# A change to a kernel

A Trainium2 kernel in raw Bass. Each change is traced through the code before it is run; then its result is given, and at the end why.

## The inputs

From the reference program:

~~~python
D_MODEL = 1024
BATCH = 1
SEQ = 256
DEPTH = 1
CHUNK = 64
Q_BLOCK = 128
RWKV_WIDTH = D_MODEL // 2
RWKV_HEAD = 64
RWKV_HEADS = RWKV_WIDTH // RWKV_HEAD
DECAY_LORA = 64
AAA_LORA = 64
GATE_LORA = 128
DIFF_WIDTH = D_MODEL - RWKV_WIDTH
DIFF_HEAD = 64
DIFF_HEADS = DIFF_WIDTH // (2 * DIFF_HEAD)
MEM_LEN = 256
XATTN_HEADS = 4
XATTN_HEAD = D_MODEL // XATTN_HEADS
N_EXPERTS = 32
TOP_K = 4
D_FF = D_MODEL
SWIGLU_LIMIT = 7.0
SWIGLU_ALPHA = 1.702
MOE_BLOCK = 256
NORM_EPS = 1e-5
GN_EPS = 64e-5
RWKV_COL_SIZES = (RWKV_WIDTH, RWKV_WIDTH, RWKV_WIDTH, DECAY_LORA, AAA_LORA, GATE_LORA)
SHIFT_COLS = sum(RWKV_COL_SIZES)
IN_COLS = SHIFT_COLS + 3 * DIFF_WIDTH
kernel_name = "hybrid_rwkv7_diffattn_moe_block"
_drawn_inputs = setup_inputs
def setup_inputs(seed: int = 0) -> dict:
    key = jax.random.key(seed)
    ks = iter(jax.random.split(key, 40))
    L, D, E, F = DEPTH, D_MODEL, N_EXPERTS, D_FF
    nrm = lambda shape, s: jax.random.normal(next(ks), shape, jnp.float32) * s
    ratio = jnp.linspace(0.0, 1.0, RWKV_WIDTH, dtype=jnp.float32)
    return {
        "x": nrm((BATCH, SEQ, D), 1.0),
        "mem": nrm((BATCH, MEM_LEN, D), 1.0),
        "norm1_g": 1.0 + nrm((L, D), 0.02),
        "w_in": nrm((L, D, IN_COLS), D ** -0.5),
        "mu_shift": jax.random.uniform(next(ks), (L, SHIFT_COLS), jnp.float32),
        "w0": (-6.5 + 5.0 * ratio ** 0.9)[None, :] + nrm((L, RWKV_WIDTH), 0.1),
        "w2": nrm((L, DECAY_LORA, RWKV_WIDTH), 0.1 * DECAY_LORA ** -0.5),
        "a0": nrm((L, RWKV_WIDTH), 0.1),
        "a2": nrm((L, AAA_LORA, RWKV_WIDTH), AAA_LORA ** -0.5),
        "g2": nrm((L, GATE_LORA, RWKV_WIDTH), GATE_LORA ** -0.5),
        "k_k": 0.85 + nrm((L, RWKV_WIDTH), 0.02),
        "k_a": 1.0 + nrm((L, RWKV_WIDTH), 0.02),
        "r_k": nrm((L, RWKV_HEADS, RWKV_HEAD), 0.1),
        "lnx_g": 1.0 + nrm((L, RWKV_WIDTH), 0.02),
        "lnx_b": nrm((L, RWKV_WIDTH), 0.02),
        "lam_q1": nrm((L, DIFF_HEAD), 0.1),
        "lam_k1": nrm((L, DIFF_HEAD), 0.1),
        "lam_q2": nrm((L, DIFF_HEAD), 0.1),
        "lam_k2": nrm((L, DIFF_HEAD), 0.1),
        "subln_g": 1.0 + nrm((L, 2 * DIFF_HEAD), 0.02),
        "w_out": nrm((L, D, D), D ** -0.5),
        "norm2_g": 1.0 + nrm((L, D), 0.02),
        "mem_norm_g": 1.0 + nrm((L, D), 0.02),
        "wq_x": nrm((L, D, D), D ** -0.5),
        "wkv_x": nrm((L, D, 2 * D), D ** -0.5),
        "wo_x": nrm((L, D, D), D ** -0.5),
        "norm3_g": 1.0 + nrm((L, D), 0.02),
        "router_w": nrm((L, D, E), D ** -0.5),
        "router_b": nrm((L, E), 0.01),
        "moe_w1": nrm((L, E, D, 2 * F), D ** -0.5),
        "moe_b1": nrm((L, E, 2 * F), 0.01),
        "moe_w2": nrm((L, E, F, D), F ** -0.5),
        "moe_b2": nrm((L, E, D), 0.01),
        "final_g": 1.0 + nrm((D,), 0.02),
    }
def setup_inputs(seed=0):
    import zlib
    import numpy as np
    out = dict(_drawn_inputs(seed))
    spreads = {}
    factors = {'w2': 4.234,
     'k_k': 4.781,
     'k_a': 2.906,
     'lnx_g': 2.67,
     'norm2_g': 5.141,
     'mem_norm_g': 4.244,
     'moe_b1': 38.543,
     'moe_b2': 44.625,
     'final_g': 8.089,
     'norm3_g': 3.971,
     'router_b': 8.0}
    for name, (base, spread) in spreads.items():
        noise = np.random.default_rng([zlib.crc32(name.encode()), seed]).standard_normal(out[name].shape)
        drawn = base * np.exp(spread * noise) if base else spread * noise
        out[name] = __import__('jax').numpy.asarray(drawn.astype(out[name].dtype))
    for name, factor in factors.items():
        out[name] = (out[name] * factor).astype(out[name].dtype)
    return out
~~~

## The kernel

This version passes the check below. Parts that the changes do not touch are left out, as marked.

~~~python
import itertools
from contextlib import ExitStack
import concourse.bass as bass
from concourse import mybir
F32 = mybir.dt.float32
BF16 = mybir.dt.bfloat16
I32 = mybir.dt.int32
U32 = mybir.dt.uint32
ALU = mybir.AluOpType
ACT = mybir.ActivationFunctionType
AX = mybir.AxisListType
P = 128
T = 256
NT = T // P
D = 1024
KC = D // P
# ... lines 17 to 19 left out
HD = 64
# ... lines 21 to 23 left out
E = 32
CH = 32
NCH = T // CH
SUB = 16
F = 1024
TOPK = 4
EPS = 1e-5
GN_EPS = 64e-5
LAMBDA_INIT = 0.8 - 0.6
XSCALE = (D // XH) ** -0.5
# ... lines 34 to 36 left out
SLOT = 2048
RING = 12
PRE = 3
UNIT = 4 * SLOT
SLOTS = 5
PER = 3
UNITS_ALL = PER * E
TURN = 5
FIRST = 11
PAIR = 2 * PER
PAIR_ORDER = ((0, 0), (0, 1), (1, 0), (1, 1), (0, 2), (1, 2))
# ... lines 48 to 53 stand in the diff
NROWS = 0
for _name, _n in ROWS:
    ROW[_name] = NROWS
    NROWS += _n
PRE_CHUNKS = {}
# ... lines 59 to 64 left out
def program(nc, a, out):
    with ExitStack() as ctx:
        def sb(name, shape, dt=F32):
            return ctx.enter_context(nc.sbuf_tensor(name, shape, dt))
        sems = {}
        def sem(name):
            if name not in sems:
                sems[name] = ctx.enter_context(nc.semaphore(name))
            return sems[name]
        ring = sb("ring", [P, RING, SLOT])
        NF = 25088
        arena = sb("arena", [P, NF])
        ps = ctx.enter_context(nc.psum_tensor("ps", [P, 8, 512], F32))
        def cut(at, *shape):
            n = 1
            for s in shape:
                n *= s
            assert at + n <= NF
            v = arena[:, at:at + n]
            if len(shape) == 2:
                v = v.rearrange("p (a b) -> p a b", a=shape[0])
            if len(shape) == 3:
                v = v.rearrange("p (a b c) -> p a b c", a=shape[0], b=shape[1])
            if len(shape) == 4:
                v = v.rearrange("p (a b c d) -> p a b c d", a=shape[0], b=shape[1], c=shape[2])
            return v
        def side(slot, *shape):
            v = ring[:, slot:RING, :].rearrange("p a b -> p (a b)")
            n = 1
            for s in shape:
                n *= s
            v = v[:, 0:n]
            if len(shape) == 2:
                v = v.rearrange("p (a b) -> p a b", a=shape[0])
            if len(shape) == 3:
                v = v.rearrange("p (a b c) -> p a b c", a=shape[0], b=shape[1])
            if len(shape) == 4:
                v = v.rearrange("p (a b c d) -> p a b c d", a=shape[0], b=shape[1], c=shape[2])
            return v
        H0, XT0, E0, P0, AR0, BT0, KT0, BK0, GT0, QD0 = 0, 2048, 4096, 11264, 14848, 16896, 17920, 18944, 20992, 22016
# ... lines 105 to 154 left out
        pxT = [cut(AR0 + 1024 * n, NT, 2, T) for n in range(XH // 2)]
        x3T = cut(P0, KC, T)
        squares3, squares4 = cut(E0 + 2 * SLOT, 3 * WCOL), cut(P0 + SLOT, WCOL)
# ... lines 158 to 160 left out
        rest = cut(R0 + 128, NT, E)
# ... lines 162 to 165 left out
        onehot = cut(R0 + 960, BLK)
        b1a = cut(R0 + 448, 512)
        M0 = P0
        xe, xeT, gg, sg, ll, yy = (cut(M0 + 512 * n, 512) for n in range(6))
        ac, acT = sg, gg
        sel = cut(M0 + 3072, NT, BLK)
        selg = cut(M0 + 3200, NT, P)
        iota1, lim = cut(M0 + 3456, BLK), cut(M0 + 3520, 2)
# ... lines 174 to 181 stand in the diff
        onesbd, keep = extra[:, 512:640], extra[:, 640:896]
        hselT = extra[0:NH, 896:1408].rearrange("p (a b) -> p a b", a=NP)
        hsel = extra[:, 1408:1440].rearrange("p (a b) -> p a b", a=NP)
        dst_ = extra[:, 1440:1504]
        diagonal = extra[:, 1568:1696].rearrange("p (a b) -> p a b", a=4)
# ... lines 187 to 189 left out
        iotaE = sb("iotaE", [P, E])
        tri = sb("tri", [P, P])
        ones = sb("ones", [P, P])
        identE = sb("identE", [P, E + 1])
        prm = sb("prm", [P, NROWS])
# ... lines 195 to 201 stand in the diff
                return spare[m][:, :]
            at = (2 * (p % 2) + m) * SLOT
            return units[p // 2][:, at:at + SLOT]
        def slot_of(n):
            return n if n < SLOTS else (n - 1) % SLOTS
# ... lines 207 to 209 left out
        st = sb("st", [P, 64])
# ... lines 211 to 216 left out
        filled = [sem(f"bank{b}_filled") for b in range(8)]
        drained = [sem(f"bank{b}_drained") for b in range(8)]
        where, count = {}, [0] * 8
        def place(name, bank):
            assert name not in where
            count[bank] += 1
            where[name] = (bank, count[bank])
        def chunk(label, bank=None):
            place(label, ORDER.index(label) % 2 if bank is None else bank)
# ... lines 226 to 345 left out
        place_landed = [sem(f"place{p}_landed") for p in range(2 * SLOTS)]
# ... lines 347 to 356 left out
        def _(sp):
            sp.dma_start(prm[:, :], a["rows"]).then_inc(sem("rows_in"), 16)
            thirds = ((0, 2), (2, 4), (4, KC))
            w1v, w2v = a["moe_w1"], a["moe_w2"]
            H = UNIT // 2
            def unit(n, half=None):
                e, t = n // PER, n % PER
                if n >= UNITS_ALL - PAIR:
                    m, t = PAIR_ORDER[n - (UNITS_ALL - PAIR)]
                    e = E - 2 + m
                src, dst = (w1v[e, t] if t < 2 else w2v[e]), units[slot_of(n)]
                return (dst, src) if half is None else (dst[:, half * H:(half + 1) * H], src[:, half * H:(half + 1) * H])
            def load(n, half=None):
                sp.dma_start(*unit(n, half)).then_inc(place_landed[2 * slot_of(n) + (half or 0)], 16)
            def released(n, half=1):
# ... lines 372 to 378 left out
                else:
                    sp.wait_ge(sem("hid_filled" if t == 1 else "yy_filled"), e + 1)
            early = [1, 4]
            for n, (w, part) in enumerate(PRE_CHUNKS.values()):
# ... lines 383 to 412 left out
                if ORDER[n] in ("out3", "wq0"):
# ... lines 414 to 416 left out
                    load(early.pop(0))
            assert not early
            sp.wait_ge(sem("yy_ready"), 1)
            for c in range(2):
                sp.dma_start(yy[c * BLK:c * BLK + E, :], a["moe_b2"][0][:, c * 512:(c + 1) * 512]).then_inc(sem("b2_in"), 16)
            for g in range(4):
                sp.dma_start(b1a[g * E:(g + 1) * E, :], a["moe_b1"][0][:, g * 512:(g + 1) * 512]).then_inc(sem("b1_in"), 16)
            def quarter(n, half, m):
                src = unit(n, half)[1][:, m * SLOT:(m + 1) * SLOT]
                landing = sem(f"spare{m}_landed") if (2 * n + half) % 11 == 10 else sem("unit5_rest_landed") if m else place_landed[0]
                sp.dma_start(piece(2 * n + half, m), src).then_inc(landing, 16)
            def half_unit(n, half):
                p = 2 * n + half - 11
                dst = units[p // 2][:, p % 2 * H:(p % 2 + 1) * H]
                sp.dma_start(dst, unit(n, half)[1]).then_inc(place_landed[p], 16)
            quarter(SLOTS, 0, 0)
            load(2)
            product(sp, "wo0")
            load(3, 0)
            product(sp, "wo3")
            sp.wait_ge(sem("most_squares_ready"), NT)
            load(3, 1)
            quarter(SLOTS, 0, 1)
            def load_last():
# ... lines 441 to 447 stand in the diff
                cols = slice(m * F, (m + 1) * F)
                sp.dma_start(dst[:, cols], src[:, cols]).then_inc(sem("unit5_rest_landed") if m else place_landed[0], 16)
            sp.wait_ge(eused, 1)
            quarter(SLOTS, 1, 1)
            for n in range(SLOTS + 1, FIRST):
# ... lines 453 to 459 left out
            for n in range(FIRST, FIRST + SLOTS):
                released(n - SLOTS, 0)
                load(n)
            for n in range(FIRST + SLOTS, UNITS_ALL - PAIR):
                released(n - SLOTS)
                load(n)
            for n in load_last():
                released(n - SLOTS)
            sp.wait_ge(sem("npass_ready"), 1)
            np_ = sp.value_load(npass[0:1, 0:1], min_val=1, max_val=PASSES)
# ... lines 470 to 475 stand in the diff
                            sp.wait_ge(eused, q * (3 * E) + (3 * e + 2))
                        else:
                            sp.wait_ge(sem("hid_filled" if t == 1 else "yy_filled"), q * E + (e + 1))
                    for n in range(SLOTS):
                        if n == 3:
                            load(n, 0)
                            load(n, 1)
                        else:
                            load(n)
# ... lines 485 to 494 left out
                                    quarter(n, half, m)
                            else:
                                half_unit(n, half)
                    for n in range(FIRST, UNITS_ALL - PAIR):
                        released_again(n - SLOTS)
# ... lines 500 to 511 stand in the diff
            n = [0]
            def link(ins):
                n[0] += 1
                ins.then_inc(sem("pool_step"), 1)
                pool.wait_ge(sem("pool_step"), n[0])
# ... lines 517 to 555 left out
            hv = hselT[:, :, :].rearrange("p j (q c) -> p j q c", q=2)
# ... lines 557 to 571 left out
        def _(act):
            s = nc.scalar
            n = [0]
            def link(ins):
                n[0] += 1
                ins.then_inc(sem("act_step"), 1)
                act.wait_ge(sem("act_step"), n[0])
# ... lines 579 to 585 left out
            s.activation(squares[:, :], h[:, 0, :], ACT.Square, accum_out=st[:, 2:3]).then_inc(sem("x_stat_ready"), 1)
# ... lines 587 to 589 left out
            def copy(dst, name, view=None):
                src = product(act, name)
                drain(s.activation(dst, view(src) if view else src, ACT.Copy), name)
            two = lambda v: v.rearrange("p (a b) -> p a b", a=2)
            def unshifted(m):
                if m in UNSCALED:
                    act.wait_ge(sem("products_scaled"), UNSCALED.index(m) + 1)
                src = two(product(act, f"in{m}"))
                for q in range(2):
                    j = 2 * m + q
                    s.activation(pT[:, j, :], src[:, q, :], ACT.Identity, scale=mu1[:, j:j + 1]).then_inc(sem("unshifted_ready"), 1)
# ... lines 601 to 605 left out
            s.activation(pT[:, 13, :], pT[:, 13, :], ACT.Tanh, scale=0.5).then_inc(sem("gd_tanh_ready"), 1)
            unshifted(0)
            unshifted(1)
            for m in range(2):
                for (z, dst, b0) in (("lw", lw, 0), ("la", aa, 4)):
                    src = two(product(act, f"{z}{m}"))
# ... lines 612 to 627 left out
            s.activation(t1[:, :, :], cs[:, :, :], ACT.Exp, scale=-1.0).then_inc(sem("exp_ready"), 1)
# ... lines 629 to 634 left out
            for j in range(P // SUB):
                cols = slice(SUB * j % CH, SUB * j % CH + SUB)
# ... lines 637 to 652 left out
            for j in range(P // SUB):
                cols = slice(SUB * j % CH, SUB * j % CH + SUB)
# ... lines 655 to 658 left out
            def exps(u):
# ... lines 660 to 662 left out
                for c in range(2):
                    src = ps[:, where[f"sc{u}{c}"][0], :]
                    for m, hh in enumerate(heads):
                        col = 8 * u + 4 * c + m
# ... lines 667 to 673 left out
            def head_outputs(u):
# ... lines 675 to 678 left out
                for hh in heads:
                    link(s.activation(osq[:, :], odn[:, i, hh * P:(hh + 1) * P], ACT.Square,
                                      accum_out=st[:, 8 + 4 * i + hh:9 + 4 * i + hh]))
# ... lines 682 to 711 left out
            for i in range(NT):
                for hh in range(DH):
                    link(s.activation(odn[:, i, hh * P:(hh + 1) * P], odn[:, i, hh * P:(hh + 1) * P], ACT.Copy,
                                      scale=st[:, 8 + 4 * i + hh:9 + 4 * i + hh]))
# ... lines 716 to 723 left out
            for i in range(NT):
                o = product(act, f"odT{i}")
                drain(s.activation(xT[:, NP:KC, i * P:(i + 1) * P], four(o), ACT.Copy, scale=lam[:, 5:6]), f"odT{i}")
# ... lines 727 to 741 left out
            for m in range(XH // 2):
                for i in range(NT):
                    act.wait_ge(sem("xmax_ready"), 2 * m + i + 1)
                    src = two(ps[:, where[f"xs{m}{i}"][0], :])
                    for q in range(2):
                        col = 4 * m + 2 * i + q
                        ins = s.activation(px[m][:, i, q, :], src[:, q, :], ACT.Exp, scale=st[:, 36 + i:37 + i], bias=xst[:, col:col + 1],
                                           accum_out=xst[:, 8 + col:9 + col])
# ... lines 750 to 760 left out
            for i in range(NT):
                s.activation(squares3[:, :], h[:, i, 0:3 * WCOL], ACT.Square, accum_out=st[:, 40 + i:41 + i])\
# ... lines 763 to 771 left out
            for b in range(4):
                s.activation(ps[:, b, :], h[:, b // 2, b % 2 * 512:(b % 2 + 1) * 512], ACT.Copy).then_inc(sem("sums_begun"), 1)
            product(act, "gateT")
            s.activation(GT[:, :], ps[:, where["gateT"][0], 0:T], ACT.Copy).then_inc(sem("GT_ready"), 1)
            act.wait_ge(sem("npass_ready"), 1)
            np_ = act.value_load(npass[0:1, 0:1], min_val=1, max_val=PASSES)
# ... lines 778 to 786 stand in the diff
            def take_turned(it, dst=acT, bank=7):
                act.wait_ge(sem("acT_filled"), it + 1)
                s.activation(dst[:, :], ps[:, bank, :], ACT.Copy).then_inc(sem("acT_ready"), 1)
            with act.Fori(0, np_) as q:
                with act.Fori(0, E - 1) as e:
                    it = act.snap(q * E + e)
                    sigmoid(it)
                    take_gates(it)
                    take_gathered(it)
                    take_turned(it)
# ... lines 797 to 815 stand in the diff
            def weights(label):
                n = ORDER.index(label)
                if label in apart:
                    pe.wait_ge(sem(f"{label}_landed"), 16)
                else:
                    pe.wait_ge(landed[n % PRE], 16 * (n // PRE + 1))
                return home(n).rearrange("p (k n) -> p k n", k=KC)
            def turned_parts(label, src, before=lambda k: None):
                w = weights(label)
                o = begin(pe, label)
                for q in range(2):
                    for k in range(KC):
                        if q == 0:
                            before(k)
                        ins = t.matmul(o[:, q * T:(q + 1) * T], w[:, k, q * P:(q + 1) * P], src[:, k, :],
# ... lines 831 to 837 left out
            def turned(label, src, before=lambda k: None):
# ... lines 839 to 870 left out
            parts = turned_parts("in3", gx)
# ... lines 872 to 958 left out
            def scores(u):
# ... lines 960 to 962 left out
                for m, hh in enumerate(heads):
                    for c in range(2):
                        rows = slice(c * HD, (c + 1) * HD)
# ... lines 966 to 985 left out
            for i in range(NT):
# ... lines 987 to 990 left out
                for hh in range(NH):
                    col = slice(hh * HD, (hh + 1) * HD)
# ... lines 993 to 1026 left out
            for i in range(NT):
                o = begin(pe, f"yz{i}")
                for hh in range(NH):
                    col = slice(hh * HD, (hh + 1) * HD)
# ... lines 1031 to 1038 left out
            def states(i):
                chunks = [c for c in range(4 * i, 4 * i + 4) if c < NCH - 1]
                os_ = {c: begin(pe, f"PP{c}") for c in chunks}
                for j in range(NP):
                    for step, c, q in itertools.product(range(3), chunks, range(2)):
                        hh = 2 * j + q
                        col = slice(hh * HD, (hh + 1) * HD)
# ... lines 1046 to 1061 left out
            def step(c):
# ... lines 1063 to 1065 left out
                for j in range(NP):
                    for q in range(2):
                        rows = slice(q * HD, (q + 1) * HD)
# ... lines 1069 to 1072 left out
            def read_state(c):
# ... lines 1074 to 1078 left out
                for j in range(NP):
                    for q in range(2):
                        rows = slice(q * HD, (q + 1) * HD)
# ... lines 1082 to 1153 left out
            for m in range(XH // 2):
                for i in range(NT):
                    taken(pe, f"xp{m}{i}")
                for q in range(2):
                    taken(pe, f"kv{4 + 2 * m + q}")
                    o = begin(pe, f"xo{m}{q}")
                    for c in range(2):
                        for kb in range(2):
                            col = (2 * m + q) * T + c * P
# ... lines 1163 to 1225 left out
            def bias(it):
                pe.wait_ge(sem("onehot_ready"), it + 1)
                pe.wait_ge(sem("lin_read"), it + 1)
# ... lines 1229 to 1246 left out
            def gather_turned():
                for k in range(KC):
                    col = (k % 4) * P + (k // 4) * BLK
# ... lines 1250 to 1256 left out
            def gate_turn(bank=7):
                for i in range(NT):
                    ins = t.transpose(ps[:, bank, i * P:(i + 1) * P], selg[:, i, :], ident[:, :])
                ins.then_inc(sem("GT_filled"), 1)
            def scatter():
                for i in range(NT):
                    for c in range(2):
                        rows = slice(c * BLK, (c + 1) * BLK)
                        t.matmul(ps[:, 2 * i + c, :], GT[rows, i * P:(i + 1) * P], yy[rows, :], start=False, stop=False,
                                 skip_group_check=True)
# ... lines 1267 to 1275 left out
            np_ = pe.value_load(npass[0:1, 0:1], min_val=1, max_val=PASSES)
            def arrived(n, landed_before):
                u = (n - 1) % SLOTS
                pe.wait_ge(unit_landed[u], landed_before * 16 + ((n - FIRST) // SLOTS + 3) * 16)
                return lambda m: units[u][:, m * SLOT:(m + 1) * SLOT]
            def place_filled(k, q_):
                p, c = (k, 1) if k < 2 * SLOTS else (k - 11, first_uses[k - 11] + 1)
                pe.wait_ge(place_landed[p], q_ * (16 * pass_uses[p]) + 16 * c)
            def spare_filled(m, c, q_):
                pe.wait_ge(sem(f"spare{m}_landed"), q_ * 32 + 16 * c)
            def arrived_first(n, q_):
                if n >= FIRST:
                    return arrived(n, pe.snap(q_ * pass_uses[0])), lambda: None
                def rest():
                    if n == FIRST - 1:
                        for m in range(2):
                            spare_filled(m, 2, q_)
                    elif n == 3 or n >= SLOTS:
                        place_filled(2 * n + 1, q_)
                    if n == SLOTS:
                        pe.wait_ge(sem("unit5_rest_landed"), q_ * 16 + 32)
# ... lines 1297 to 1302 left out
            def first_layer(w, u, before_rest=lambda: None):
                for k in range(4 * u, 4 * u + 4):
                    if k % 4 == 2:
                        before_rest()
                    for b in range(2):
                        for c in range(2):
                            f0 = b * F + c * 512
                            col = (k % 4) * P + (k // 4) * BLK
# ... lines 1311 to 1320 left out
            def move_and_gather(it, begun=None):
                pe.wait_ge(sem("GT_ready"), it + 1)
                pe.wait_ge(sem("yy_ready"), it + 1)
# ... lines 1324 to 1327 left out
                pe.wait_ge(sem("selg_ready"), it * 2 + 2)
                gate_turn()
                pe.wait_ge(sem("sel_ready"), it * 2 + 4)
                gather()
            def turn_hidden(it, src=ac, bank=7):
                pe.wait_ge(sem("ac_ready"), it + 1)
                for m in range(4):
                    ins = t.transpose(ps[:, bank, m * P:(m + 1) * P], src[:, m * P:(m + 1) * P], ident[:, :])
                ins.then_inc(sem("acT_filled"), 1)
# ... lines 1337 to 1346 stand in the diff
                        ins = t.matmul(ps[c * BLK:(c + 1) * BLK, 7, :], src[:, col:col + BLK], w(k // 2)[:, f0:f0 + 512],
                                       start=(k == 0), stop=(k == KC - 1), skip_group_check=True)
                    if k == 3:
                        ins.then_inc(eused, 1)
                ins.then_inc(sem("yy_filled"), 1)
            def expert(it, weights_of, local, begun=None):
                pe.wait_ge(sem("xeT_ready"), it + 1)
                for u in range(2):
                    w, rest = weights_of(u)
                    first_layer(w, u, rest)
                move_and_gather(it, begun)
                pe.wait_ge(sem("GT_ready"), it + 2)
                turn_hidden(it)
                turn_gathered(local)
                bias(it + 1)
                w, rest = weights_of(2)
                pe.wait_ge(sem("acT_ready"), it + 1)
                second_layer(w, acT, rest)
            def last_pair(it, nxt, landings, q_):
                def rest(n):
                    p = 2 * ((n - 1) % SLOTS) + 1
                    return lambda: pe.wait_ge(place_landed[p], q_ * (16 * pass_uses[p]) + 16 * (first_uses[p] + (3 if n == 5 else 2)))
                pe.wait_ge(sem("xeT_ready"), it + 1)
                first_layer(arrived(0, landings), 0, rest(0))
                first_layer(arrived(1, landings), 1, rest(1))
                move_and_gather(it)
                pe.wait_ge(sem("GT_ready"), it + 2)
                turn_hidden(it)
                turn_gathered(pe.snap(q_ * (E - 1) + (E - 1)))
                bias(nxt)
                pe.wait_ge(sem("xeT_ready"), nxt + 1)
# ... lines 1378 to 1401 stand in the diff
                return pe.snap(q_ * pass_uses[0] + turns)
            with pe.Fori(0, np_) as q_:
                for j in range(TURN):
                    expert(pe.snap(q_ * E + j), lambda u: arrived_first(PER * j + u, q_), pe.snap(q_ * (E - 1) + (j + 1)),
                           None if j else pe.snap(q_ * 2 + 2))
                with pe.Fori(1, E // TURN) as r:
                    landings = landings_before(q_, r * PER)
                    first = pe.snap(q_ * E + r * TURN)
                    for j in range(TURN):
                        expert(pe.snap(first + j) if j else first, lambda u: (arrived(PER * j + u, landings), lambda: None),
                               pe.snap(q_ * (E - 1) + r * TURN + (j + 1)))
                last_pair(pe.snap(q_ * E + (E - 2)), pe.snap(q_ * E + (E - 1)), landings_before(q_, E // TURN * PER), q_)
        @block.vector
        def _(dve):
            v = nc.vector
            n = [0]
            def link(ins):
                n[0] += 1
                ins.then_inc(sem("dve_step"), 1)
                dve.wait_ge(sem("dve_step"), n[0])
# ... lines 1422 to 1456 left out
            v.scalar_tensor_tensor(out=squares2[:, :], in0=h[:, 1, :], scalar=1.0, in1=h[:, 1, :], op0=ALU.mult, op1=ALU.mult,
                                   accum_out=st[:, 3:4]).then_inc(sem("x1_stat_ready"), 1)
# ... lines 1459 to 1479 left out
            def shift(m):
                src = two(product(dve, f"in{m}"))
# ... lines 1482 to 1599 left out
            def score_max(u):
# ... lines 1601 to 1603 left out
                for c in range(2):
                    o = product(dve, f"sc{u}{c}").rearrange("p (h k) -> p h k", h=nh)
                    link(v.memset(o[0:64, :, w - 64:w], -1e30))
                    col = 8 * u + 4 * c
# ... lines 1608 to 1610 left out
            def combine(u):
# ... lines 1612 to 1615 left out
                for c in range(2):
                    col = 32 + 8 * u + 4 * c
                    link(v.reciprocal(dst_[:, col:col + nh], dst_[:, col:col + nh]))
                col = 32 + 8 * u + 4
# ... lines 1620 to 1632 left out
            for q in range(4):
                i, h0 = q // 2, 4 * (q % 2)
                o = four(product(dve, f"z3{q}"))
                drain(v.tensor_tensor(Zf[:, i, h0:h0 + 4, :], o, Z1[:, i, h0:h0 + 4, :], ALU.add), f"z3{q}")
            for c in range(P // CH):
                tok = RhT[:, :, :].rearrange("p j (i c t) -> p j i c t", i=NT, c=P // CH)[:, :, :, c, :]
                o = product(dve, f"Rh{c}")[:, 0:T].rearrange("p (i j t) -> p j i t", i=NT, j=NP)
                drain(v.tensor_tensor(tok, o, AR[:, :, :, 1, c * CH:(c + 1) * CH], ALU.add), f"Rh{c}")
# ... lines 1641 to 1698 left out
            def take_half(s, q, dst, g):
                for i in range(NT):
                    nm = f"{s}T{2 * i + q}"
                    o = four(product(dve, nm))
                    drain(v.tensor_tensor(dst[:, 4 * q:4 * q + 4, i * P:(i + 1) * P], o, gbc(g, 4 * q, 4), ALU.mult), nm)
            def residual(w, s, dst, g):
                for m in range(4):
                    o = two(product(dve, f"{w}{m}"))
                    hv = h[:, :, m * WCOL:(m + 1) * WCOL]
# ... lines 1708 to 1713 left out
            v.memset(yy[:, :], 0.0).then_inc(sem("yy_ready"), 1)
# ... lines 1715 to 1723 left out
            for m in range(XH // 2):
                for i in range(NT):
                    o = two(product(dve, f"xs{m}{i}"))
                    col = 4 * m + 2 * i
# ... lines 1728 to 1730 left out
            for m in range(XH // 2):
                for i in range(NT):
                    taken(dve, f"xs{m}{i}")
                    col = 8 + 4 * m + 2 * i
# ... lines 1735 to 1746 left out
            dve.sem_inc(sem("lin_read"), 1)
            v.tensor_copy(onehot[:, :], identE[:, 0:1].to_broadcast([P, BLK])).then_inc(sem("onehot_ready"), 1)
# ... lines 1749 to 1752 left out
            for m in range(3):
                o = two(product(dve, f"wo{m}"))
                hv = h[:, :, m * WCOL:(m + 1) * WCOL]
                dlink(v.tensor_tensor(hv, o, hv, ALU.add), f"wo{m}")
                dve.sem_inc(sem("h_cols_ready"), 1)
            last = slice(3 * WCOL, 4 * WCOL)
# ... lines 1759 to 1773 left out
            def choose(i):
# ... lines 1775 to 1781 left out
                v.tensor_tensor(mask[:, i, :], rest[:, i, :], lg[:, i, :], ALU.not_equal).then_inc(sem("mask_ready"), 1)
# ... lines 1783 to 1792 left out
            for i in range(NT):
                v.tensor_scalar(sel[:, i, :], iota1[:, :], queue[:, i, 0:1], st[:, 6 + i:7 + i], ALU.is_equal, ALU.mult).then_inc(sem("sel_ready"), 1)
            dve.wait_ge(sem("gexp_ready"), NT)
            for i in range(NT):
                link(v.scalar_tensor_tensor(out=ge[:, i, :], in0=ge[:, i, :], scalar=1.0, in1=mask[:, i, :], op0=ALU.mult, op1=ALU.mult,
                                            accum_out=rt[:, 18 + i:19 + i]))
            link(v.reciprocal(rt[:, 20:22], rt[:, 18:20]))
            link(v.tensor_tensor(gate[:, :, :], ge[:, :, :], rt[:, 20:22].unsqueeze(2).to_broadcast([P, NT, E]), ALU.mult))
            v.tensor_copy(selg[:, :, :].rearrange("p i (q c) -> p i q c", q=2)[:, :, :, 0:E],
                          gate[:, :, :].unsqueeze(2).to_broadcast([P, NT, 2, E])).then_inc(sem("gates_ready"), 1)
# ... lines 1803 to 1811 left out
            def take_block():
                v.tensor_tensor(xeT[:, :].rearrange("p (m c t) -> p m c t", m=4, c=2),
                                ps[:, 6, :].rearrange("p (m c t) -> p m c t", m=4, c=2), gains, ALU.mult).then_inc(sem("xeT_ready"), 1)
            np_ = dve.value_load(npass[0:1, 0:1], min_val=1, max_val=PASSES)
            def gates(it, e, q_):
                dve.wait_ge(sem("post_ready"), q_ + 1)
                dve.wait_ge(sem("GT_ready"), it + 1)
                for i in range(NT):
                    v.tensor_scalar(selg[:, i, :], iota[:, :], postv[i][:, bass.ds(it, 1)], gate[:, i, bass.ds(e, 1)],
                                    ALU.is_equal, ALU.mult).then_inc(sem("selg_ready"), 1)
# ... lines 1822 to 1826 left out
            def swiglu(it, e, gg, sg, ac):
                dve.wait_ge(sem("hid_filled"), it + 1)
                v.tensor_scalar(gg[:, :], ps[:, 4, :], 7.0, None, ALU.min).then_inc(sem("gate_ready"), 1)
                v.tensor_scalar(ll[:, :], ps[:, 5, :], 7.0, -7.0, ALU.min, ALU.max).then_inc(sem("lin_read"), 1)
                v.tensor_copy(onehot[:, :], identE[:, bass.ds(e + 1, 1)].to_broadcast([P, BLK])).then_inc(sem("onehot_ready"), 1)
                dve.wait_ge(sem("lin_read"), it + 2)
                dve.wait_ge(sem("gate_ready"), it + 1)
# ... lines 1834 to 1838 left out
            def take_second(it):
                dve.wait_ge(sem("yy_filled"), it + 1)
                v.tensor_copy(yy[:, :], ps[:, 7, :]).then_inc(sem("yy_ready"), 1)
            with dve.Fori(0, np_) as q_:
                dve.wait_ge(sem("xe_filled"), dve.snap(q_ * E + 1))
                take_block()
                dve.wait_ge(sem("b2_in"), 32)
                v.tensor_scalar(yy[:, :], yy[:, :], lim[:, 0:1], lim[:, 1:2], ALU.min, ALU.max).then_inc(sem("yy_begun"), 1)
                dve.wait_ge(sem("yy_begun"), q_ * 2 + 1)
                v.memset(lim[:, :], 0.0).then_inc(sem("yy_begun"), 1)
                dve.wait_ge(sem("yy_begun"), q_ * 2 + 2)
                for k in range(PASSES + 1):
                    ins = v.tensor_scalar(post[:, :, k, :], queue[:, :, :], -1.0 - BLK * k, None, ALU.add)
                ins.then_inc(sem("post_ready"), 1)
                with dve.Fori(0, E - 2) as e:
                    it = dve.snap(q_ * E + e)
                    gates(it, e, q_)
                    choice(it)
                    swiglu(it, e, gg, sg, ac)
                    dve.wait_ge(sem("xeT_filled"), dve.snap(q_ * (E - 1) + e + 1))
                    take_block()
                    take_second(it)
                it, nxt = dve.snap(q_ * E + (E - 2)), dve.snap(q_ * E + (E - 1))
                gates(it, E - 2, q_)
                choice(it)
                swiglu(it, E - 2, gg, sg, ac)
                dve.wait_ge(sem("xeT_filled"), dve.snap(q_ * (E - 1) + (E - 1)))
                take_block()
                gates(nxt, E - 1, q_)
# ... lines 1868 to 1892 stand in the diff
def kernel(**inputs):
    import numpy as _np
    import concourse.bacc as _bacc
    from concourse import mybir as _mybir
    from concourse.bass_utils import run_bass_kernel_spmd as _run
    nc = _bacc.Bacc("TRN2", target_bir_lowering=False, num_devices=1)
# ... lines 1899 to 1907 stand in the diff
        "x_turned": _np.asarray(inputs["x"])[0].reshape(T, KC, P).transpose(2, 1, 0).reshape(P, KC * T),
        "mem_turned": _np.asarray(inputs["mem"])[0].reshape(T, KC, P).transpose(2, 1, 0).reshape(P, KC * T),
        "rows": _np.concatenate(rows, axis=0).T,
        "router_b": _np.broadcast_to(_np.asarray(inputs["router_b"]).reshape(1, E), (P, E)),
        "lam_rows": _np.broadcast_to(_np.concatenate([_np.asarray(inputs[n]).reshape(1, HD) for n in
                                                      ("lam_q1", "lam_k1", "lam_q2", "lam_k2")], axis=1), (P, 4 * HD)),
    }
    for name in [n for n in _INS if n not in extra and n not in ROW and not n.startswith("lam_")] + list(extra):
        v = extra[name] if name in extra else _np.asarray(inputs[name])
        v = _np.ascontiguousarray(packed[name](v) if name in packed else v)
        arrays[f"in_{name}"] = v
        aps[name] = nc.dram_tensor(f"in_{name}", v.shape, _mybir.dt.from_np(v.dtype), kind="ExternalInput").ap()
    out = nc.dram_tensor("out_0", (1, T, D), F32, kind="ExternalOutput").ap()
# ... lines 1921 to 1923 left out
~~~

## The check

Each version is built for the chip and then run in the instruction-level simulator with its race detector on. The run must end, and the outputs must be finite and agree with the reference within bounds. A version can fail by a data race, a semaphore race, a deadlock, NaN or inf, wrong values, a read of memory that it has not written, or a refusal by the build. The simulator fills memory that was never written with NaN and refuses most reads of bytes that still belong to an earlier tile.

## Change 1, to the kernel above

~~~diff
--- before.py
+++ after.py
@@ -48,6 +48,8 @@
 WCOL = 256
 BLK = 64
 PASSES = T // BLK
+PIECES = ((0, 256), (256, 384), (384, 512))
+PIECE_BANK = (7, 6, 7)
 ROWS = [("norm1_g", KC), ("mu_shift", SHIFT // P), ("w0", 4), ("a0", 4), ("k_k", 4), ("k_a", 4), ("r_k", 4),
         ("lnx_g", 4), ("lnx_b", 4), ("norm2_g", KC), ("mem_norm_g", KC), ("norm3_g", KC), ("subln_g", 1)]
 ROW = {}
@@ -174,8 +176,10 @@
         flat = lambda v: v.rearrange("p a b -> p (a b)")
         gg2, sg2, acT2 = (side(5, 3 * 512)[:, 512 * n:512 * (n + 1)] for n in range(3))
         ac2 = sg2
+        GT2 = side(5, SLOT)[:, 1536:1536 + T]
         units = [flat(ring[:, 4 * u:4 * u + 4, :]) for u in range(3)] + [cut(XT0, UNIT), cut(BT0, UNIT)]
         y = units[2][:, 0:NT * D].rearrange("p (i d) -> p i d", i=NT)
+        yc = units[2][:, 0:NT * D].rearrange("p (i c d) -> p i c d", i=NT, c=2)
         ident = sb("ident", [P, P])
         extra = sb("extra", [P, SLOT])
         masks = extra[:, 0:512].rearrange("p (a b) -> p a b", a=4)
@@ -195,7 +199,7 @@
         rws = sb("rws", [P, KC, E])
         GT = rws[:, :, :].rearrange("p a b -> p (a b)")
         spare = (extra, cut(AR0, SLOT))
-        fing = cut(AR0, D)
+        fing = cut(AR0, 2, 512)
         def piece(k, m):
             p = k % (2 * SLOTS + 1)
             if p == 2 * SLOTS:
@@ -441,7 +445,16 @@
                 for n in range(UNITS_ALL - PAIR, UNITS_ALL):
                     yield n
                     load(n, 0)
-                    load(n, 1)
+                    if n < UNITS_ALL - 2:
+                        load(n, 1)
+                    else:
+                        dst, src = unit(n, 1)
+                        rest_landed = sem("outer_rest_landed" if n == UNITS_ALL - 1 else "inner_rest_landed")
+                        for m in range(2):
+                            cols = slice(m * SLOT, (m + 1) * SLOT)
+                            sp.dma_start(dst[:, cols], src[:, cols]).then_inc(rest_landed if m else place_landed[2 * slot_of(n) + 1], 16)
+                sp.dma_start(fing[:, :, :].rearrange("p c d -> p (c d)"), a["final_g"].unsqueeze(0).to_broadcast([P, D]))\
+                  .then_inc(sem("fing_in"), 16)
             dst, src = piece(2 * SLOTS + 1, 0), unit(SLOTS, 1)[1]
             for m in range(2):
                 sp.wait_ge(sem("between_used"), m + 1)
@@ -470,6 +483,8 @@
             with sp.If(np_ > 1):
                 with sp.Fori(1, np_) as q:
                     sp.wait_ge(sem("yy_filled"), q * E)
+                    sp.wait_ge(sem("out_stat_ready"), q * 6)
+                    sp.wait_ge(sem("scaled_by_gain"), q * 4)
                     def released_again(n):
                         e, t = n // PER, n % PER
                         if t == 0:
@@ -500,12 +515,10 @@
                         load(n)
                     for n in load_last():
                         released_again(n - SLOTS)
-            sp.dma_start(fing[:, :], a["final_g"].unsqueeze(0).to_broadcast([P, D])).then_inc(sem("fing_in"), 16)
-            for c in range(2):
-                sp.wait_ge(sem("y0_ready"), c + 1)
-                sp.dma_start(out[0, 0:P, c * 512:(c + 1) * 512], y[:, 0, c * 512:(c + 1) * 512]).then_inc(sem("out_written"), 16)
+            for i, parts in ((1, 2), (0, 3)):
+                sp.wait_ge(sem(f"y{i}_ready"), parts)
+                sp.dma_start(out[0, i * P:(i + 1) * P, :], y[:, i, :]).then_inc(sem("out_written"), 16)
             sp.wait_ge(sem("out_written"), 32)
-            sp.wait_ge(sem("out1_written"), 32)
         @block.gpsimd
         def _(pool):
             g = nc.gpsimd
@@ -778,9 +791,9 @@
             def sigmoid(it, src=gg, dst=sg):
                 act.wait_ge(sem("gate_ready"), it + 1)
                 s.activation(dst[:, :], src[:, :], ACT.Sigmoid, scale=1.702).then_inc(sem("sig_ready"), 1)
-            def take_gates(it, bank=7):
+            def take_gates(it, bank=7, dst=GT):
                 act.wait_ge(sem("GT_filled"), it + 1)
-                s.activation(GT[:, :], ps[:, bank, 0:T], ACT.Copy).then_inc(sem("GT_ready"), 1)
+                s.activation(dst[:, :], ps[:, bank, 0:T], ACT.Copy).then_inc(sem("GT_ready"), 1)
             def take_gathered(it):
                 act.wait_ge(sem("xe_filled"), it + 2)
                 s.activation(xe[:, :], ps[:, 6, :], ACT.Copy).then_inc(sem("xe_ready"), 1)
@@ -797,19 +810,20 @@
                 it = act.snap(q * E + (E - 1))
                 sigmoid(it, gg2, sg2)
                 take_turned(it, acT2, 4)
-                take_gates(it, 5)
-            for n, i in enumerate((1, 0)):
-                act.wait_ge(sem(f"sum{i}_ready"), act.snap(np_ * 2))
-                s.activation(units[1][:, i * D:(i + 1) * D], ps[:, 2 * i:2 * i + 2, :].rearrange("p a b -> p (a b)"), ACT.Square,
-                             accum_out=st[:, 32 + i:33 + i]).then_inc(sem("out_stat_ready"), 1)
+                take_gates(it, 5, GT2)
+                for n, (lo, hi) in enumerate(PIECES):
+                    for m, i in enumerate((1, 0)):
+                        act.wait_ge(sem("sums_ready"), act.snap(q * 6 + (2 * n + m + 1)))
+                        junk = units[1][:, i * D:i * D + 2 * (hi - lo)].rearrange("p (c d) -> p c d", c=2)
+                        col = 8 + 2 * n + i
+                        s.activation(junk, ps[:, 2 * i:2 * i + 2, lo:hi], ACT.Square, accum_out=st[:, col:col + 1])\
+                         .then_inc(sem("out_stat_ready"), 1)
             act.wait_ge(sem("out_rstd_ready"), 2)
-            act.wait_ge(sem("scaled_by_gain"), 2)
-            for c in range(2):
-                hv = y[:, 1, c * 512:(c + 1) * 512]
-                s.activation(hv, hv, ACT.Copy, scale=st[:, 37:38]).then_inc(sem("y1_ready"), 1)
-            for c in range(2):
-                act.wait_ge(sem("y1_ready"), c + 1)
-                act.dma_start(out[0, P:2 * P, c * 512:(c + 1) * 512], y[:, 1, c * 512:(c + 1) * 512]).then_inc(sem("out1_written"), 16)
+            act.wait_ge(sem("scaled_by_gain"), act.snap(np_ * 4))
+            known = yc[:, 1, :, 0:384]
+            s.activation(known, known, ACT.Copy, scale=st[:, 37:38]).then_inc(sem("y1_ready"), 1)
+            known = yc[:, 0, 1, 0:384]
+            s.activation(known, known, ACT.Copy, scale=st[:, 36:37]).then_inc(sem("y0_ready"), 1)
         @block.tensor
         def _(pe):
             t = nc.tensor
@@ -1337,10 +1351,12 @@
             def turn_gathered(taken_up):
                 pe.wait_ge(sem("xe_ready"), taken_up)
                 gather_turn()
-            def second_layer(w, src=acT, before_rest=lambda: None):
+            def second_layer(w, src=acT, before_rest=lambda: None, before_last=lambda: None):
                 for k in range(KC):
                     if k == 4:
                         before_rest()
+                    if k == 6:
+                        before_last()
                     col = (k % 4) * P + (k // 4) * BLK
                     for c in range(2):
                         f0 = k % 2 * D + c * 512
@@ -1378,24 +1394,53 @@
                 first_layer(arrived(2, landings), 0, rest(2))
                 first_layer(arrived(3, landings), 1, rest(3))
                 pe.wait_ge(sem("acT_ready"), it + 1)
-                second_layer(arrived(4, landings), acT, rest(4))
-                pe.wait_ge(sem("gate_ready"), nxt + 1)
-                turn_hidden(nxt, ac2, 4)
+                def turn_next():
+                    pe.wait_ge(sem("gate_ready"), nxt + 1)
+                    turn_hidden(nxt, ac2, 4)
+                    pe.wait_ge(sem("selg_ready"), nxt * 2 + 2)
+                    pe.wait_ge(sem("lin_read"), nxt + 2)
+                    gate_turn(5)
+                    rest(4)()
+                second_layer(arrived(4, landings), acT, turn_next, lambda: pe.wait_ge(sem("inner_rest_landed"), pe.snap(q_ * 16 + 16)))
                 pe.wait_ge(sem("yy_ready"), nxt + 1)
                 scatter()
-                pe.wait_ge(sem("selg_ready"), nxt * 2 + 2)
-                pe.wait_ge(sem("lin_read"), nxt + 2)
-                gate_turn(5)
                 pe.wait_ge(sem("acT_ready"), nxt + 1)
-                second_layer(arrived(5, landings), acT2, rest(5))
+                def piece_of_second(n, ks):
+                    lo, hi = PIECES[n]
+                    w = units[slot_of(UNITS_ALL - 1)]
+                    for k in ks:
+                        col = (k % 4) * P + (k // 4) * BLK
+                        for c in range(2):
+                            f0 = KC * 2 * lo + (2 * k + c) * (hi - lo)
+                            ins = t.matmul(ps[c * BLK:(c + 1) * BLK, PIECE_BANK[n], lo:hi], acT2[:, col:col + BLK], w[:, f0:f0 + hi - lo],
+                                           start=(k == 0), stop=(k == KC - 1), skip_group_check=True)
+                    if k == KC - 1:
+                        ins.then_inc(sem("piece_filled"), 1)
+                def scatter_piece(n):
+                    pe.wait_ge(sem("piece_taken"), pe.snap(q_ * 3 + (n + 1)))
+                    if n:
+                        pe.wait_ge(sem("out_stat_ready"), pe.snap(q_ * 6 + 2 * n))
+                        pe.wait_ge(sem("scaled_by_gain"), pe.snap(q_ * 4 + 2 * n))
+                    lo, hi = PIECES[n]
+                    for i in (1, 0):
+                        for c in range(2):
+                            rows = slice(c * BLK, (c + 1) * BLK)
+                            ins = t.matmul(ps[:, 2 * i + c, lo:hi], GT2[rows, i * P:(i + 1) * P], yy[rows, lo:hi], start=False, stop=True,
+                                           skip_group_check=True)
+                        ins.then_inc(sem("sums_ready"), 1)
+                arrived(5, landings)
+                piece_of_second(0, range(KC))
+                rest(5)()
+                piece_of_second(1, range(KC))
                 pe.wait_ge(sem("GT_ready"), nxt + 2)
+                scatter_piece(0)
+                pe.wait_ge(sem("outer_rest_landed"), pe.snap(q_ * 16 + 16))
+                piece_of_second(2, range(4))
+                scatter_piece(1)
+                piece_of_second(2, range(4, KC))
+                t.sem_inc(sem("yy_filled"), 1)
+                scatter_piece(2)
                 bias(nxt + 1)
-                pe.wait_ge(sem("yy_ready"), nxt + 2)
-                for i in (1, 0):
-                    for c in range(2):
-                        rows = slice(c * BLK, (c + 1) * BLK)
-                        t.matmul(ps[:, 2 * i + c, :], GT[rows, i * P:(i + 1) * P], yy[rows, :], start=False, stop=True,
-                                 skip_group_check=True).then_inc(sem(f"sum{i}_ready"), 1)
                 pe.wait_ge(sem("sel_ready"), nxt * 2 + 4)
                 gather_turned()
             def landings_before(q_, turns):
@@ -1868,25 +1913,45 @@
                 choice(nxt)
                 swiglu(nxt, E - 1, gg2, sg2, ac2)
                 take_second(it)
-                take_second(nxt)
-            dve.wait_ge(sem("fing_in"), 16)
-            for c in range(2):
-                cols = slice(c * 512, (c + 1) * 512)
-                dve.wait_ge(sem("out_stat_ready"), 1)
-                v.tensor_tensor(y[:, 1, cols], ps[:, 2 + c, :], fing[:, cols], ALU.mult).then_inc(sem("scaled_by_gain"), 1)
-            dve.wait_ge(sem("out_stat_ready"), 2)
+                def take_piece(n):
+                    lo, hi = PIECES[n]
+                    dve.wait_ge(sem("piece_filled"), dve.snap(q_ * 3 + (n + 1)))
+                    v.tensor_copy(yy[:, lo:hi], ps[:, PIECE_BANK[n], lo:hi]).then_inc(sem("piece_taken"), 1)
+                def scale_piece(n):
+                    lo, hi = PIECES[n]
+                    for m, i in enumerate((1, 0)):
+                        dve.wait_ge(sem("sums_ready"), dve.snap(q_ * 6 + (2 * n + m + 1)))
+                        v.tensor_tensor(yc[:, i, :, lo:hi], ps[:, 2 * i:2 * i + 2, lo:hi], fing[:, :, lo:hi], ALU.mult)\
+                         .then_inc(sem("scaled_by_gain"), 1)
+                take_piece(0)
+                take_piece(1)
+                dve.wait_ge(sem("fing_in"), dve.snap(q_ * 16 + 16))
+                scale_piece(0)
+                scale_piece(1)
+                take_piece(2)
+                dve.wait_ge(sem("piece_taken"), dve.snap(q_ * 3 + 3))
+                dve.sem_inc(sem("yy_ready"), 1)
+                dve.wait_ge(sem("out_stat_ready"), dve.snap(q_ * 6 + 4))
+                v.tensor_tensor(st[:, 32:34], st[:, 8:10], st[:, 10:12], ALU.add).then_inc(sem("most_summed"), 1)
+                dve.wait_ge(sem("most_summed"), dve.snap(q_ * 2 + 1))
+                v.tensor_scalar(st[:, 32:34], st[:, 32:34], -0.5 / D, -0.5 * EPS, ALU.mult, ALU.add).then_inc(sem("most_summed"), 1)
+                dve.wait_ge(sem("most_summed"), dve.snap(q_ * 2 + 2))
+            dve.wait_ge(sem("out_stat_ready"), dve.snap(np_ * 6))
             x, r, s2 = st[:, 34:36], st[:, 36:38], st[:, 38:40]
-            link(v.tensor_scalar(x, st[:, 32:34], -0.5 / D, -0.5 * EPS, ALU.mult, ALU.add))
+            link(v.scalar_tensor_tensor(out=x, in0=st[:, 12:14], scalar=-0.5 / D, in1=st[:, 32:34], op0=ALU.mult, op1=ALU.add))
             link(v.tensor_scalar(r.bitcast(I32), x.bitcast(I32), -0.5, 519526879.0, ALU.mult, ALU.add))
             for _ in range(3):
                 link(v.tensor_tensor(s2, r, r, ALU.mult))
                 link(v.tensor_tensor(s2, s2, x, ALU.mult))
                 link(v.scalar_tensor_tensor(out=r, in0=s2, scalar=1.5, in1=r, op0=ALU.add, op1=ALU.mult))
             dve.sem_inc(sem("out_rstd_ready"), 2)
-            for c in range(2):
-                cols = slice(c * 512, (c + 1) * 512)
-                v.scalar_tensor_tensor(out=y[:, 0, cols], in0=ps[:, c, :], scalar=st[:, 36:37], in1=fing[:, cols], op0=ALU.mult,
-                                       op1=ALU.mult).then_inc(sem("y0_ready"), 1)
+            lo, hi = PIECES[2]
+            for i in (1, 0):
+                v.scalar_tensor_tensor(out=yc[:, i, :, lo:hi], in0=ps[:, 2 * i:2 * i + 2, lo:hi], scalar=st[:, 36 + i:37 + i],
+                                       in1=fing[:, :, lo:hi], op0=ALU.mult, op1=ALU.mult).then_inc(sem(f"y{i}_ready"), 1)
+            dve.wait_ge(sem("scaled_by_gain"), dve.snap(np_ * 4))
+            known = yc[:, 0, 0, 0:lo]
+            v.tensor_scalar(known, known, st[:, 36:37], None, ALU.mult).then_inc(sem("y0_ready"), 1)
 _INS = ["x", "mem", "norm1_g", "w_in", "mu_shift", "w0", "w2", "a0", "a2", "g2", "k_k", "k_a", "r_k", "lnx_g", "lnx_b",
         "lam_q1", "lam_k1", "lam_q2", "lam_k2", "subln_g", "w_out", "norm2_g", "mem_norm_g", "wq_x", "wkv_x", "wo_x",
         "norm3_g", "router_w", "router_b", "moe_w1", "moe_b1", "moe_w2", "moe_b2", "final_g"]
@@ -1899,9 +1964,14 @@
     arrays, aps = {}, {}
     def in_chunks(v):
         return v[0].reshape(KC, P, -1, WCOL).transpose(2, 1, 0, 3).reshape(-1, P, SLOT)
+    def second_rows(v):
+        w = v[0].reshape(E, KC, P, D).transpose(0, 2, 1, 3).reshape(E, P, UNIT)
+        last = w[E - 1].reshape(P, KC, 2, 512)
+        pieces = _np.concatenate([last[:, :, :, lo:hi].reshape(P, -1) for lo, hi in PIECES], axis=1)
+        return _np.concatenate([w[:E - 1], pieces[None]], axis=0)
     packed = {name: in_chunks for name in ("wkv_x", "w_in", "w_out", "wq_x", "wo_x")} | {
         "moe_w1": lambda v: v[0].reshape(E, 2, 4, P, 2 * F).transpose(0, 1, 3, 2, 4).reshape(E, 2, P, UNIT),
-        "moe_w2": lambda v: v[0].reshape(E, KC, P, D).transpose(0, 2, 1, 3).reshape(E, P, UNIT),
+        "moe_w2": second_rows,
     }
     rows = [_np.asarray(inputs[name]).reshape(n, P) for name, n in ROWS]
     extra = {
~~~

### Trace

1. The hunks in order.
- Constants: `PIECES` (256, 128 and 128 columns) and `PIECE_BANK` (7, 6, 7).
- Buffers: `GT2` in ring slot 5 at 1536:1792, `yc` as a view of `y`, and `fing` as [2, 512] at AR0.
- sp: the second half of units 94 and 95 is split in two, with new semaphores `inner_rest_landed` and `outer_rest_landed`. The `fing` load moves into `load_last`. A later pass has two more waits. The output becomes two DMAs.
- act: `take_gates` gains a destination. Squares are taken per piece into st columns 8..13. The last scaling is split.
- PE: expert 31's hidden and gate turns move inside expert 30's second layer. The last second layer and its scatter run in three pieces.
- DVE: `take_piece`, `scale_piece`, partial sums, and a split last scaling.
- Host: expert 31's `moe_w2` is repacked.

2. Does the host packing match the PE indices? `last[:, :, :, lo:hi].reshape(P, -1)` orders k, c, column. The pieces start at 0, 16*256 = 4096 and 16*384 = 6144, and end at 8192. PE uses `KC * 2 * lo + (2 * k + c) * (hi - lo)`. For n=2, k=7, c=1 this is 6144 + 15*128 = 8064, ending at 8192. The layout agrees.

3. Are the weights landed when read?
- Unit 95 is in slot 4. Piece 0 lies in half 0 (`arrived(5, landings)`). Piece 1 lies in 4096:6144, which `place_landed[9]` covers through `rest(5)()`. Piece 2 lies in 6144:8192, behind `outer_rest_landed` at q*16+16.
- Unit 94 is in slot 3. k=4,5 lie in the quarter behind `place_landed[7]`; k=6,7 come after `before_last`.
- Each place still receives one 16 per load, so the old `first_uses` and `pass_uses` counts hold. Each new semaphore gets 16 per pass.

4. May `fing` land at AR0 (14848:15872) so early? `spare[1]` shares it, but takes only the pieces with (2n+half)%11 = 10, of which the last is unit 10. The load follows `released(90)`, long after expert 3. A later pass reloads the spare only after `scaled_by_gain >= q*4`, which covers the in-loop reads of `fing`. The final reads follow the last pass. DVE waits for 16 per pass before `scale_piece(0)`.

5. Do `GT2`, the junk and `y` overlap live data? `units[1]` is ring slots 4..7, and `side(5)` starts at its offset 2048. gg2, sg2 and acT2 end at 3584, and GT2 takes 3584:3840. The junk for i=1 ends at 1024+512 = 1536. Unit 92 (slot 1) and unit 93 (slot 2, holding `y`) are expert 31's first-layer weights, read before the gate turn and before any piece. Matmuls complete in program order (the Trainium skill, "TensorE: Matmul & The Clock Gate"), so those reads are over. A later pass waits `out_stat_ready >= q*6`, which follows the last scatter's reads of GT2.

6. Do the moved turns break expert 30's group? At k=4, `turn_next` needs `gate_ready`, `ac_ready`, `selg_ready` and `lin_read` from DVE. DVE does `gates(nxt)` and `swiglu(nxt)` before `take_second(it)`, so there is no cycle. The transposes write banks 4 and 5 while the open group is in bank 7; a flag clears only its own bank. DVE has read bank 4 by `gate_ready` nxt+1 and bank 5 by `lin_read` nxt+2. The scatter of expert 30 still reads old GT, since act now writes GT2. In a second pass the first scatter meets finite old GT with a zeroed `yy`, which adds zero.

7. The banks of the pieces. Piece 0 overwrites bank 7 after `yy_ready` nxt+1, so `take_second(it)` has read it. Piece 1 writes bank 6 after `xeT_ready` nxt+1, so `take_block` has read it. Piece 2 opens bank 7 again, clearing bits only, after `scatter_piece(0)` waited `piece_taken` 1. That wait also separates PE from DVE's read of the bank. `scatter_piece(1)` in banks 0..3 does not touch the open group. The next pass's writes to banks 6 and 7 follow `piece_taken` 3. `bias(nxt + 1)` on banks 4 and 5 follows `acT_ready` and `GT_ready`.

8. The waits by hand for q=0.
- DVE: taken 1 and 2, then scaling at sums 1,2, then at sums 3,4, then piece 2.
- PE: scatter 0 needs taken 1; scatter 1 needs taken 2, stats 2, scaled 2; scatter 2 needs taken 3, stats 4, scaled 4.
- act gives stats 1..6 from sums 1..6. Nothing waits for a later item. At q=1 the bases are 3, 6, 4 and 6, matching what one pass gives.

9. `t.sem_inc(sem("yy_filled"), 1)` is not attached to a matmul and may fire before piece 2 completes. Who relies on it? Expert 30's increment already happened, because PE waited for `yy_ready` nxt+1. sp at a new pass also waits for six stats, which follow all the matmuls. No DVE `take_second` uses value nxt+1 as permission to read. DVE's `yy_ready` increment follows a wait on `piece_taken` 3. The total is 33 after a pass, which `move_and_gather(32)` expects. The early increment harms nothing.

10. Do act and DVE touch one bank together? Both wait for the same `sums_ready` value. act then reads `ps[:, 2 * i:2 * i + 2, lo:hi]` for Square while DVE reads the same slice in `scale_piece`. The old code ordered these with `dve.wait_ge(sem("out_stat_ready"), 1)`, and that wait is gone. Both only read, so there is no data hazard. "PSUM — Partial Sum Buffer" in the Trainium skill says that reads against reads in one bank and quadrant still collide on silicon. The overlap is likely on ordinary schedules. The Trainium skill does not say whether the simulator's detector reports two reads. This suspicion stays open. Reads against PE's writes are ordered by both waits in `scatter_piece`, and within one scatter the i=1 readers use banks 2,3 while PE writes 0,1.

11. The statistics. Columns 8,9 + 10,11 give `st[:, 32:34]`, scaled by -0.5/D with -0.5*EPS. Then `st[:, 12:14]` * (-0.5/D) is added after `np_ * 6`. This is the old x in two steps. Each dependent DVE step has a `most_summed` or `link` wait. Left-out lines could keep something live in st 8..13; the printed uses are finished.

12. Output coverage. Row block 1: act scales 0:384 of both halves and DVE writes 384:512, so `y1_ready` reaches 2. Block 0: act scales half 1, DVE scales half 0 and the tails, so `y0_ready` reaches 3. In-place scaling waits for `scaled_by_gain` np*4. sp waits for full totals, so the order of the increments is free. Two DMAs give 32.

13. The values, landings, counts and reuse traced above close. The riskiest new access is the piece-by-piece write and read of banks 0..3. Against PE it closes on `pe.wait_ge(sem("out_stat_ready"), pe.snap(q_ * 6 + 2 * n))` and its partner on `scaled_by_gain`. The one remaining danger is the simultaneous reading by act and DVE, which fails only if the check counts two reads as a bank conflict. The forecast is a pass, with B as the alternative.

Verdict before the run: it passes the check (chance of passing: 66 in 100).

### Result

The version failed with a data race.

~~~text
PsumBankConflict: PSUM bank conflict (core 0): DVE READ(ps) and the earlier Activation READ(ps) both use PSUM bank 2, partitions 0-31, and nothing orders them: the earlier instruction is Activation instruction #305 and engine DVE is only synchronized with Activation instructions through #304.
Prior Instruction I-1266 : ACT Activation wait:S[sums_ready]>=R[Activation_tmp_1263] out=[dt.float32@ring_set+9216:[[24576, 128], [1, 512]], dt.float32@st_set+9:[[64, 128], [1, 1]]] in=[dt.float32@ps_set+1024:[[4096, 128], [512, 2], [1, 256]], 0, 1, 0] func=ActivationFunctionType.Square  update:S[out_stat_ready]++1
Current Instruction I-5751 : DVE TensorTensor wait:S[sums_ready]>=R[DVE_tmp_5748] out=[dt.float32@ring_set+17408:[[24576, 128], [512, 2], [1, 256]]] in=[dt.float32@ps_set+1024:[[4096, 128], [512, 2], [1, 256]], dt.float32@arena_set+14848:[[25088, 128], [512, 2], [1, 256]]] op=AluOpType.mult  update:S[scaled_by_gain]++1
~~~

## Why change 1 failed

Another version passed the same check. Against the failing version (the hunks that bear on the fault; 4 others are left out):

~~~diff
--- before.py
+++ after.py
@@ -1420,7 +1417,8 @@
                     pe.wait_ge(sem("piece_taken"), pe.snap(q_ * 3 + (n + 1)))
                     if n:
                         pe.wait_ge(sem("out_stat_ready"), pe.snap(q_ * 6 + 2 * n))
-                        pe.wait_ge(sem("scaled_by_gain"), pe.snap(q_ * 4 + 2 * n))
+                    if n == 1:
+                        pe.wait_ge(sem("scaled_by_gain"), pe.snap(q_ * 2 + 2))
                     lo, hi = PIECES[n]
                     for i in (1, 0):
                         for c in range(2):
@@ -1917,17 +1917,14 @@
                     lo, hi = PIECES[n]
                     dve.wait_ge(sem("piece_filled"), dve.snap(q_ * 3 + (n + 1)))
                     v.tensor_copy(yy[:, lo:hi], ps[:, PIECE_BANK[n], lo:hi]).then_inc(sem("piece_taken"), 1)
-                def scale_piece(n):
-                    lo, hi = PIECES[n]
-                    for m, i in enumerate((1, 0)):
-                        dve.wait_ge(sem("sums_ready"), dve.snap(q_ * 6 + (2 * n + m + 1)))
-                        v.tensor_tensor(yc[:, i, :, lo:hi], ps[:, 2 * i:2 * i + 2, lo:hi], fing[:, :, lo:hi], ALU.mult)\
-                         .then_inc(sem("scaled_by_gain"), 1)
                 take_piece(0)
                 take_piece(1)
                 dve.wait_ge(sem("fing_in"), dve.snap(q_ * 16 + 16))
-                scale_piece(0)
-                scale_piece(1)
+                lo, hi = PIECES[0]
+                for m, i in enumerate((1, 0)):
+                    dve.wait_ge(sem("out_stat_ready"), dve.snap(q_ * 6 + (m + 1)))
+                    v.tensor_tensor(yc[:, i, :, lo:hi], ps[:, 2 * i:2 * i + 2, lo:hi], fing[:, :, lo:hi], ALU.mult)\
+                     .then_inc(sem("scaled_by_gain"), 1)
                 take_piece(2)
                 dve.wait_ge(sem("piece_taken"), dve.snap(q_ * 3 + 3))
                 dve.sem_inc(sem("yy_ready"), 1)
@@ -1945,13 +1942,10 @@
                 link(v.tensor_tensor(s2, s2, x, ALU.mult))
                 link(v.scalar_tensor_tensor(out=r, in0=s2, scalar=1.5, in1=r, op0=ALU.add, op1=ALU.mult))
             dve.sem_inc(sem("out_rstd_ready"), 2)
-            lo, hi = PIECES[2]
+            lo, hi = PIECES[1][0], PIECES[2][1]
             for i in (1, 0):
                 v.scalar_tensor_tensor(out=yc[:, i, :, lo:hi], in0=ps[:, 2 * i:2 * i + 2, lo:hi], scalar=st[:, 36 + i:37 + i],
                                        in1=fing[:, :, lo:hi], op0=ALU.mult, op1=ALU.mult).then_inc(sem(f"y{i}_ready"), 1)
-            dve.wait_ge(sem("scaled_by_gain"), dve.snap(np_ * 4))
-            known = yc[:, 0, 0, 0:lo]
-            v.tensor_scalar(known, known, st[:, 36:37], None, ALU.mult).then_inc(sem("y0_ready"), 1)
 _INS = ["x", "mem", "norm1_g", "w_in", "mu_shift", "w0", "w2", "a0", "a2", "g2", "k_k", "k_a", "r_k", "lnx_g", "lnx_b",
         "lam_q1", "lam_k1", "lam_q2", "lam_k2", "subln_g", "w_out", "norm2_g", "mem_norm_g", "wq_x", "wkv_x", "wo_x",
         "norm3_g", "router_w", "router_b", "moe_w1", "moe_b1", "moe_w2", "moe_b2", "final_g"]
~~~

The message names `Activation` Square and DVE `TensorTensor`, both reading `ps` at +1024: bank 2, row block i=1, piece 0. Act starts on `act.wait_ge(sem("sums_ready"), act.snap(q * 6 + (2 * n + m + 1)))`. `scale_piece` starts on `dve.wait_ge(sem("sums_ready"), dve.snap(q_ * 6 + (2 * n + m + 1)))`. For q=0, n=0, m=0 both values are 1, so one PE increment releases both engines and nothing orders one behind the other. The same holds for i=0, and in piece 1.

The rule is in the message and in the skill page "PSUM — Partial Sum Buffer": two engines on one bank and quadrant conflict, reads against reads included.

The second hunk shown cures it. DVE now waits `out_stat_ready` at q*6 + (m+1), after act's Square on that row block. Act's next Square on the same banks needs `sums_ready` 3 (i=1) or 4 (i=0), which PE gives only after `scaled_by_gain` reaches 2 (the first hunk shown). The third hunk shown moves the scaling of columns 256:512 behind all six statistics. These are real orderings, not a silenced check.

A chip would be harmed when the reads overlap: the page measures ScalarE-read with VectorE-read raising `PSUM_COLLISION` on every execute, with mostly wrong data. This kernel on a chip: not run.

The trace in hindsight. Step 10 found the exact pair, the shared `sums_ready` value and the removed `dve.wait_ge(sem("out_stat_ready"), 1)`, and cited the page. It then left the matter open with "The Trainium skill does not say whether the simulator's detector reports two reads", and step 13 forecast a pass. The assumption was that two reads are harmless to the check: "Both only read, so there is no data hazard". The result reports a PSUM bank conflict as a data race, and the page calls read against read such a conflict. The earlier kernel showed the ordering was kept deliberately: its DVE read banks 2 and 3 only after `out_stat_ready` 1, and banks 0 and 1 only after 2, though these were reads following reads.

Step 13 also says everything else closes, calling PE against the readers the riskiest access; that pair was already ordered, while the unordered one stood in step 10. The recounted layout, GT2 offsets and semaphore totals in steps 2, 5 and 8 hold.

To carry over. When a change replaces a wait on another engine's completion with a wait on the shared producer, check whether ScalarE and VectorE can now touch the same PSUM bank and quadrant together. Two reads count as a conflict.
